# A change to a kernel

A Trainium2 kernel in raw Bass. Each change is traced through the code before it is run; then its result is given, and at the end why.

## The inputs

From the reference program:

~~~python
D_MODEL = 1024
BATCH = 1
SEQ = 512
DEPTH = 4
DEC_BATCH = 8
DEC_SEQ = 8
PAST_LEN = 1024
PAGE_SIZE = 128
N_MIXERS = 3
N_GMLP_LAYERS = (DEPTH + 2) // 3
N_CONV_LAYERS = (DEPTH + 1) // 3
N_MLA_LAYERS = DEPTH // 3
ALPHA = (2.0 * DEPTH) ** 0.25
BETA = (8.0 * DEPTH) ** -0.25
LN_EPS = 1e-5
RMS_EPS = 1e-6
GMLP_DIM = 2 * D_MODEL
GMLP_GROUPS = 8
GMLP_CHUNK = 128
CONV_WIDTH = 31
MLA_HEADS = 8
MLA_Q_RANK = 384
MLA_KV_RANK = 256
MLA_NOPE = 128
MLA_ROPE = 64
MLA_V = 128
ROPE_THETA = 10000.0
Q_BLOCK = 128
MLA_SCALE = (MLA_NOPE + MLA_ROPE) ** -0.5
FFN_DIM = ((8 * D_MODEL + 3 * 256 - 1) // (3 * 256)) * 256
kernel_name = 'hybrid_gmlp_conformer_mla_adaln_deepnorm_step'
~~~

The reference program's inputs, by name, type and shape:

~~~text
x_prompt: float32 [1, 512, 1024]
x_sample: float32 [8, 8, 1024]
cache_ckv: float32 [1, 80, 128, 256]
cache_krope: float32 [1, 80, 128, 64]
state_conv: float32 [1, 8, 30, 1024]
page_table: int32 [8, 8]
c_prompt: float32 [1, 1024]
c_sample: float32 [8, 1024]
ada_w: float32 [4, 1024, 6144]
ada_b: float32 [4, 6144]
ln_mix_g: float32 [4, 1024]
ln_mix_b: float32 [4, 1024]
ln_ffn_g: float32 [4, 1024]
ln_ffn_b: float32 [4, 1024]
ffn_w_gate: float32 [4, 1024, 2816]
ffn_w_up: float32 [4, 1024, 2816]
ffn_w_down: float32 [4, 2816, 1024]
gmlp_w_in: float32 [2, 1024, 4096]
gmlp_ln_g: float32 [2, 2048]
gmlp_ln_b: float32 [2, 2048]
gmlp_w_s: float32 [2, 8, 128, 128]
gmlp_b_s: float32 [2, 8, 128]
gmlp_w_out: float32 [2, 2048, 1024]
conv_w_pw1: float32 [1, 1024, 2048]
conv_b_pw1: float32 [1, 2048]
conv_w_dw: float32 [1, 31, 1024]
conv_b_dw: float32 [1, 1024]
conv_ln_g: float32 [1, 1024]
conv_ln_b: float32 [1, 1024]
conv_w_pw2: float32 [1, 1024, 1024]
conv_b_pw2: float32 [1, 1024]
mla_w_down: float32 [1, 1024, 704]
mla_g_q: float32 [1, 384]
mla_g_kv: float32 [1, 256]
mla_w_uq: float32 [1, 384, 1536]
mla_w_uk: float32 [1, 256, 8, 128]
mla_w_uv: float32 [1, 256, 8, 128]
mla_w_o: float32 [1, 1024, 1024]
~~~

## The kernel

This version passes the check below. Parts that the changes do not touch are left out, as marked.

~~~python
from contextlib import ExitStack
import numpy as np
import concourse.bass as bass
from concourse import mybir
F32 = mybir.dt.float32
F32R = mybir.dt.float32r
I32 = mybir.dt.int32
ACT = mybir.ActivationFunctionType
ALU = mybir.AluOpType
AX = mybir.AxisListType
P = 128
D = 1024
KT = D // P
SEQ = 512
DEC_B, DEC_T = 8, 8
NS = DEC_B * DEC_T
TOK = SEQ + NS
HALF = TOK // 2
HP = SEQ - HALF
TT = 5
DEPTH = 4
NC = 1 + DEC_B
# ... lines 23 to 30 left out
HEADS, NOPE, ROPE, VD = 8, 128, 64, 128
QR, KVR = 384, 256
DOWN = QR + KVR + ROPE
PAGES, PAGE = 8, 128
PAST = PAGES * PAGE
R = HEADS * DEC_T
ALPHA = (2.0 * DEPTH) ** 0.25
LN_EPS, RMS_EPS = 1e-5, 1e-6
SCALE = (NOPE + ROPE) ** -0.5
NEG = -1e30
UNIT = 1024
SLOTS, BANKS = 5, 4
# ... lines 43 to 49 left out
    last = 4 + (l % 3 == 0)
    return {5: 3, 9: 4, 13: 4, 17: last}, 8 - last
def ada_behind(l, m):
    return ada_groups(l)[0].get(m, 0) if l < DEPTH else 0
def ada_used_by(l, m):
    return ADA_FIRST + sum(n for t, n in ada_groups(l)[0].items() if t <= m)
def ada_ring(l):
# ... lines 57 to 62 stand in the diff
FULL = SAMPLES + DEC_B * (CTX + DEC_T)
XW = SEQ + QT * (TG - 1)
class Tally:
    def __init__(self, start=0):
        self.n = start
    def up(self, k=1):
        self.n += k
        return self.n
# ... lines 71 to 81 left out
def trunk(nc, A, O):
    ctx = ExitStack()
    with ctx:
        def sem(name):
            return ctx.enter_context(nc.semaphore(name))
# ... lines 87 to 94 left out
        def sb(name, shape, dt=F32):
# ... lines 96 to 110 left out
        ident = sb("ident", [P, P])
# ... lines 112 to 124 left out
        pt_sb = sb("pt_sb", [1, DEC_B * PAGES], I32)
# ... lines 126 to 209 left out
        sp_ = at("sp_", [P, PAST + P], F32, qr_at)
        spT = at("spT", [P, PAGES + 1, P], F32, qr_at + size([P, PAST + P]))
        qas = sp3("qas", [P, 2, DEC_B, HEADS, DEC_T])
        mk = Place(kn_at, size([P, HEADS, SEQ]), "mla-kn")
        pgrT = mk("pgrT", [P, PAST])
        scx = mk("scx", [P, KVR])
# ... lines 216 to 222 left out
        smask = ml("smask", [P, DEC_B // 2, P])
        cmask = ml("cmask", [P, P])
        att = ml("att", [P, 4, 8])
        satt = ml("satt", [P, 8])
# ... lines 227 to 235 left out
        pgT = ms("pgT", [P, 2, 2, PAST])
        pgrs = [ms("pgr0", [P, PAGES, 2, ROPE])]
# ... lines 238 to 253 left out
        pgs = (pg_a, pg_b, pg_c)
# ... lines 255 to 263 left out
        pb = ctx.enter_context(nc.psum_tensor("pb", [P, 8, 512], F32))
        const_in = sem("const_in")
        const_made = sem("const_made")
        raw_full = [sem(f"raw_full{i}") for i in range(SLOTS)]
# ... lines 268 to 277 left out
        acc_ready = sem("acc_ready")
        acc_free = sem("acc_free")
        aux_ready = sem("aux_ready")
        aux_free = sem("aux_free")
# ... lines 282 to 339 left out
        nm_ready = sem("nm_ready")
        sc_free = sem("sc_free")
        p_ready = sem("p_ready")
        pt_ready = sem("pt_ready")
        pt_copied = sem("pt_copied")
        mask_in = sem("mask_in")
# ... lines 346 to 351 stand in the diff
        yt_ready = sem("yt_ready")
        yt_copied = sem("yt_copied")
        mv_ready = sem("mv_ready")
        sd_ready = sem("sd_ready")
        rs_ready = sem("rs_ready")
# ... lines 357 to 363 left out
        def per_row(t, e, m):
            r = t[:, e % RING_T, m, :]
            return r[:, 0:1], r[:, 1:NC].unsqueeze(2).to_broadcast([P, DEC_B, DEC_T])
        def bt(ap):
            return ap.rearrange("p (b t) -> p b t", b=DEC_B)
        def full_s(ap):
            return ap[:, SAMPLES:].rearrange("p (b t) -> p b t", b=DEC_B)
# ... lines 371 to 384 left out
        DCH = ((0, 256), (256, 256), (512, 192))
        class Plan:
# ... lines 387 to 394 left out
            def product(self, n, *done):
                self.products += n
                for u in done:
                    self.freed[u] = self.products
        plan = Plan()
# ... lines 400 to 403 left out
        def plan_down_norm(w, k0, kt, by_half=False):
# ... lines 405 to 435 left out
        def plan_conv(l):
            j = l // 3
            for m in range(KT):
# ... lines 439 to 445 left out
                else:
                    plan.product(3, us[0])
                    plan.product(1, us[1])
                plan.mark[l, m] = len(plan.srcs)
            plan_down_norm(A["conv_w_pw2"][j], 0, KT, by_half=True)
        def plan_mla(l):
            j = l // 3
            wd, wq = A["mla_w_down"][j], A["mla_w_uq"][j]
            for c, (c0, n) in enumerate(DCH):
                us = [plan.unit(wcols(wd, 4 * kh, 4 * kh + 4, c0, n)) for kh in range(2)]
                first_two(c, us)
            wr = wq.rearrange("(k p) (h n) -> k p h n", p=P, h=HEADS)
            for c in range(2):
                u = plan.unit(*[wr[k, :, 4 * c:4 * c + 4, NOPE:] for k in range(3)])
                plan.product(TT, u)
            for h in range(HEADS):
                u = plan.unit(wcols(wq, 0, 3, h * (NOPE + ROPE), NOPE))
                plan.product(2, u)
                if h:
                    plan.product(1)
            plan.product(1)
# ... lines 467 to 473 stand in the diff
            for n, (first, count) in enumerate(GU):
                for m in range(first, first + count):
                    if m == 1:
                        continue
                    us = [plan.unit(wcols(w, 0, KT, (m + e) * P, P)) for e in range(2 if m == 0 else 1) for w in (wg, wu)]
                    if m == 0:
                        plan.product(4)
                        for u in us:
                            plan.product(1, u)
                        m = 1
                    else:
                        plan.product(3, us[0])
                        plan.product(1, us[1])
                    plan.mark[l, "m", m] = len(plan.srcs)
                if n < 2:
                    plan_down_all(wd, first, count)
                    plan.mark[l, "d", n] = len(plan.srcs)
            plan_down_norm(wd, GU[2][0], GU[2][1])
            plan.mark[l, "end"] = len(plan.srcs)
        plan.product(2 * TT)
        for l in range(DEPTH):
            (plan_gmlp, plan_conv, plan_mla)[l % 3](l)
            plan.mark[l, "mix"] = len(plan.srcs)
            plan_ffn(l)
        N_UNITS = len(plan.srcs)
        landed = []
# ... lines 500 to 506 stand in the diff
        tail_banks = {}
        def tail_rows(tt):
            return P if tt < TT - 1 else NS
        def first_order(n_blocks):
# ... lines 511 to 517 left out
        ada_b = A["ada_b"].rearrange("l (m c) -> (l m) c", c=P)
        loads = [
            (ident[:], A["c_ident"]),
# ... lines 521 to 523 left out
        for n, name in enumerate(("ln_mix_g", "ln_mix_b", "ln_ffn_g", "ln_ffn_b")):
            loads.append((stage[32 * n:32 * n + 32, 2, :], A[name].rearrange("l (m c) -> (l m) c", c=P)))
        row = 0
# ... lines 527 to 531 left out
        def _(sp):
            for dst, src in loads[0::2]:
                sp.dma_start(dst, src).then_inc(const_in, 16)
            U = Tally()
            def load_to(end):
                while U.n < end:
                    u = U.n
                    s = u % SLOTS
                    if u >= SLOTS:
                        sp.wait_ge(acc_ready, plan.freed[u - SLOTS])
                    at_ = 0
                    for src in plan.srcs[u]:
                        words = src.shape[1] * src.shape[2]
                        sp.dma_start(w_raw[:, s, at_:at_ + words].rearrange("p (k n) -> p k n", k=src.shape[1]), src
                                     ).then_inc(raw_full[s], 16)
                        at_ += words
                    U.up()
            AP = Tally(KT)
            def ada_to(l, end):
                while AP.n < ADA_PAIRS * l + min(ada_ring(l) if l else ADA_PAIRS, end):
                    p = AP.n - ADA_PAIRS * l
                    g, k = divmod(p, KT)
                    if l == 0:
                        buf, full, _, free = ada_place(p)
# ... lines 556 to 560 left out
                    sp.dma_start(buf.unsqueeze(1), wcols(A["ada_w"][l], k, k + 1, g * 2048, 2048)).then_inc(full, 16)
# ... lines 562 to 572 left out
            def ffn(l):
# ... lines 574 to 584 left out
                else:
                    load_to(plan.mark[l, "mix"])
                    for n, name in enumerate(("ln_ffn_g", "ln_ffn_b")):
                        sp.dma_start(fgb[:, n], A[name][l].partition_broadcast(P)).then_inc(fgb_in, 16)
# ... lines 589 to 592 left out
            for l in range(DEPTH):
# ... lines 594 to 610 left out
                elif l % 3 == 1:
                    conv_in = plan.mark[l, KT - 1]
                    load_to(conv_in + 3)
                    sp.wait_ge(acc_ready, plan.freed[conv_in - 1])
                    ada_conv_to(l, 20)
                    load_to(conv_in + 5)
                    ada_conv_to(l, 24)
                    a_n.up(16)
                else:
                    load_to(plan.mark[l, "q"] - HEADS)
                    sp.wait_ge(d_ready, 1 + TT)
                    sp.dma_start(uv0[:], A["mla_w_uv"][j].rearrange("(c p) h v -> p c (h v)", p=P)
                                 ).then_inc(uv_full, 16)
                    sp.dma_start(cmask[:], A["c_causal"]).then_inc(mask_in, 16)
                    pairs = A["c_smask"].rearrange("r (p b) c -> b r p c", b=2)
                    for b in range(2):
                        sp.dma_start(smask[R * b:R * (b + 1)], pairs[b]).then_inc(mask_in, 16)
                    load_to(plan.mark[l, "q"])
                    sp.wait_ge(pt_in, 16)
                    sp.wait_ge(vt_free, 8)
                    for p in range(DEC_B // 2):
# ... lines 632 to 649 stand in the diff
                ffn(l)
                a_n.up(2 * FFN // P)
            def y_rows(tt, cols):
                dst = (O["y_prompt"][0, tt * P:(tt + 1) * P, cols] if tt < TT - 1
                       else O["y_sample"].rearrange("b t d -> (b t) d")[:, cols])
                sp.dma_start(dst, yt[0:tail_rows(tt), tt, cols]).then_inc(y_out, 16)
# ... lines 656 to 676 left out
        def _(pool):
# ... lines 678 to 695 left out
            def conv(l):
                for m in range(KT):
# ... lines 698 to 706 left out
                    nc.gpsimd.tensor_tensor(prods[m % 2][:], win, one(wdT, m).unsqueeze(1).unsqueeze(1)
                                            .to_broadcast([P, DEC_B, DEC_T, CW]), ALU.mult).then_inc(prod_ready, 1)
# ... lines 709 to 712 left out
                    if m == 3:
                        pool.wait_ge(xa_ready, 16 * (2 * l + 1))
                        xs = xa[:, :, SEQ:].rearrange("p m (b t) -> p m b t", b=DEC_B)
                        nc.gpsimd.tensor_tensor(xs, xs, gbw[:, :, 1:NC].unsqueeze(3)
                                                .to_broadcast([P, KT, DEC_B, DEC_T]), ALU.add).then_inc(bias_in, 1)
            for l in range(DEPTH):
                if l % 3 == 1:
                    conv(l)
                elif l % 3 == 2:
# ... lines 722 to 727 left out
                    pool.wait_ge(pg_used, 3)
# ... lines 729 to 737 left out
        def _(pe):
# ... lines 739 to 755 left out
            def mm(out, lhsT, rhs, start, stop):
                return nc.tensor.matmul(out, lhsT, rhs, start=start, stop=stop)
            def ada_pair(p, first, end, conv_bank=None):
# ... lines 759 to 765 left out
                if l == 0:
                    buf, full, count, _ = ada_place(pl)
# ... lines 768 to 797 left out
            def acc_bank():
                pe.wait_ge(acc_free, G.n + 1)
                return G.n % BANKS
            def aux_bank():
                pe.wait_ge(aux_free, X.n + 1)
                return BANKS + X.n % BANKS
            def product(out, ks, w_at, parts, w_moves=False):
                return part_product(out, ks, w_at, parts, True, True, w_moves)
# ... lines 806 to 838 left out
            def transposes(parts):
                b = aux_bank()
                for n, (c0, src) in enumerate(parts):
                    rows, cols = src.shape
                    last = nc.tensor.transpose(pb[0:cols, b, c0:c0 + rows], src, ident[0:rows, 0:rows])
                last.then_inc(aux_ready, 1)
                X.up()
# ... lines 846 to 869 left out
            def two_banks(t, h):
                banks = []
# ... lines 872 to 1188 left out
            def mla(l):
# ... lines 1190 to 1223 left out
                for k in range(3):
                    for tt in range(TT):
                        rows = (ckv[:, tt, k * P:(k + 1) * P] if k < 2
# ... lines 1227 to 1237 left out
                def absorb(h):
# ... lines 1239 to 1243 left out
                    last.then_inc(acc_ready, 1)
# ... lines 1245 to 1264 left out
                pe.wait_ge(aux_free, X.n + BANKS)
# ... lines 1266 to 1269 left out
                pe.wait_ge(acc_free, G.n + BANKS)
# ... lines 1271 to 1273 left out
                pe.wait_ge(aux_free, X.n + BANKS)
# ... lines 1275 to 1293 left out
                def contexts(n):
                    qb, h = divmod(n, HEADS)
                    pe.wait_ge(pt_copied, n + 1)
                    pe.wait_ge(acc_free, G.n + BANKS - 1)
                    for kb in range(qb + 1):
                        last = mm(pb[:, n % 2, 0:P], vtok[:, kb, h * P:(h + 1) * P], pT[:, n % 2, kb, :],
                                  kb == 0, kb == qb)
                    last.then_inc(acc_ready, 1)
# ... lines 1302 to 1313 left out
                        scores(i + 2)
                    for n in (2 * i, 2 * i + 1):
                        contexts(n)
                pe.wait_ge(sc_free, NA)
                pe.wait_ge(pt_copied, NA)
# ... lines 1319 to 1349 stand in the diff
                                mm(pair_rows(b, n, k1 - k0), qas[:, c, 2 * p + n].rearrange("p h t -> p (h t)"), k,
                                   c == 0, False)
                        for n in range(2):
                            rows = slice(ROPE * n, ROPE * (n + 1))
# ... lines 1354 to 1364 stand in the diff
                    if p + 1 < PAIRS:
                        turn_pages(p + 1)
                    else:
# ... lines 1368 to 1398 stand in the diff
                        G.up()
                AR.up(16)
                down_norm(KT, by_half=True, between=last_samples, early=early)
            for l in range(DEPTH):
                (gmlp, conv, mla)[l % 3](l)
                for n, (first, count) in enumerate(GU):
# ... lines 1405 to 1413 left out
        def _(act):
            fn = nc.scalar.activation
            G, Q, SV, VNA, KA, LA = Tally(), Tally(), Tally(), Tally(), Tally(), Tally()
            for dst, src in loads[1::2]:
                act.dma_start(dst, src).then_inc(const_in, 16)
            act.dma_start(x_in[:, 0:4, :], A["x_prompt"][0].rearrange("(t p) d -> p t d", p=P)).then_inc(x_full, 16)
            act.dma_start(x_in[0:NS, 4, :], A["x_sample"].rearrange("b t d -> (b t) d")).then_inc(x_full, 16)
            for p in range(KT):
                buf, loaded, _, _ = ada_place(p)
                act.dma_start(buf.unsqueeze(1), wcols(A["ada_w"][0], p, p + 1, 0, 2048)).then_inc(loaded, 16)
# ... lines 1424 to 1429 left out
            def square(m0, m1, h):
                act.wait_ge(y_ready, YR.up())
                fn(sq[:, m0:m1, half_cols(h)], xa[:, m0:m1, half_cols(h)], ACT.Square).then_inc(sq_ready, 1)
# ... lines 1433 to 1438 left out
            def deviation(t, h):
                b_mean, b_sq = stat_banks[t, h]
                act.wait_ge(mean_ready, MN.up())
                fn(sqt[:, h, :], pb[:, b_mean, 0:HALF], ACT.Square).then_inc(sq_ready, 1)
                act.wait_ge(var_ready, SV.up())
                fn(pb[:, b_sq, 0:HALF], pb[:, b_sq, 0:HALF], ACT.Sqrt, bias=epsl[:, 0:1]).then_inc(std_ready, 1)
            def apply(t, early, loads=None):
                for h in range(2):
# ... lines 1447 to 1451 left out
                    for g in range(2):
# ... lines 1453 to 1455 left out
                        for i in range(4):
# ... lines 1457 to 1459 left out
                            for dst in (hf[:, g, i, 0:w], h_hi[:, m, h * HALF:h * HALF + w]):
                                last = fn(dst, xa[:, m, h * HALF:h * HALF + w], ACT.Identity,
                                          scale=cs[:, t % RING_T, m, 0:1], bias=cb[:, t % RING_T, m, 0:1])
# ... lines 1463 to 1470 left out
            def residuals(t):
                act.wait_ge(h_ready, 4 * (t + 1))
                for h in range(2):
                    for m in range(KT):
                        fn(xa[:, m, half_cols(h)], xa[:, m, half_cols(h)], ACT.Identity,
                           scale=ag[:, t, m:m + 1], bias=ab[:, t, m:m + 1]).then_inc(xa_ready, 1)
            def final():
                def copy_out(n, tt, q):
                    rows = tail_rows(tt)
# ... lines 1480 to 1487 left out
                def standard(out, rows, tt, cols):
                    fn(out, yt[0:rows, tt, cols], ACT.Identity, scale=rs[0:rows, tt:tt + 1],
                       bias=nmr[0:rows, tt:tt + 1]).then_inc(xh_ready, 1)
# ... lines 1491 to 1498 left out
                for tt in range(2, TT):
                    rows = tail_rows(tt)
# ... lines 1501 to 1534 left out
            def gmlp(l):
# ... lines 1536 to 1549 left out
                def normalise_v(g):
# ... lines 1551 to 1555 left out
                    for tt in range(TT):
                        last = fn(vn[:, g % 2, tt, :], v_sb[:, tt, g * 256:(g + 1) * 256], ACT.Identity,
                                  scale=vrs[:, tt:tt + 1], bias=vnb[:, tt:tt + 1])
# ... lines 1559 to 1593 left out
            def conv(l):
# ... lines 1595 to 1600 left out
                def spread(m):
# ... lines 1602 to 1604 left out
                    for q in range(QT):
                        src = full[QC * q:QC * (q + 1), m % 3, 0:XW]
                        src = bass.AP(tensor=src.tensor, offset=src.offset, ap=[src.ap[0], [1, QT], [1, XW]])
                        dst = x4[:, m % 2, q]
# ... lines 1609 to 1625 left out
                for h in range(2):
                    for m in range(KT):
# ... lines 1628 to 1632 left out
                        for dst in (hf[:, g, i, :], a_hi[:, m, half_cols(h)]):
                            last = fn(dst, yc[:, m, half_cols(h)], ACT.Silu,
                                      scale=par[:, C_CG + m:C_CG + m + 1], bias=par[:, C_CB + m:C_CB + m + 1])
# ... lines 1636 to 1640 left out
            def mla_loads():
                act.dma_start(rtab[:], A["c_rope"]).then_inc(mla_in, 16)
                act.dma_start(gqk[:, 0:QR], A["mla_g_q"][0].partition_broadcast(P)).then_inc(mla_in, 16)
                act.dma_start(gqk[:, QR:], A["mla_g_kv"][0].partition_broadcast(P)).then_inc(mla_in, 16)
# ... lines 1645 to 1648 left out
            def mla(l):
# ... lines 1650 to 1652 left out
                def square_sums(n, width, c0, tts):
# ... lines 1654 to 1659 left out
                    fn(part_, part_, ACT.Sqrt, scale=1.0 / width, bias=epsl[:, 1:2]).then_inc(ssq_ready, 1)
                square_sums(0, QR, 0, range(TT))
                for q in range(4):
                    act.wait_ge(uk_ready, q + 1)
                    fn(ukT[:, 2 * q:2 * q + 2, :].rearrange("p h c -> p (h c)"),
                       pb[:, BANKS + (turn_at[0] + q) % BANKS, :], ACT.Copy).then_inc(aux_free, 1)
                square_sums(1, KVR, QR, range(4))
                square_sums(1, KVR, QR, range(4, TT))
                for k in range(3):
                    act.wait_ge(kt_ready, k + 1)
                    fn(ckvT[:, k, 0:SEQ] if k < 2 else krT[:, 0:SEQ], pb[:, k, :], ACT.Copy).then_inc(kt_copied, 1)
                fn(ckvT[:, :, SEQ:], pb[:, 3, 0:2 * P].rearrange("p (k t) -> p k t", k=2)[:, :, NS:], ACT.Copy
                   ).then_inc(kt_copied, 1)
                fn(krT[:, SEQ:], pb[:, 3, 2 * P + NS:3 * P], ACT.Copy).then_inc(kt_copied, 1)
# ... lines 1674 to 1682 left out
                for n in range(HEADS):
                    act.wait_ge(kvt_ready, n + 1)
                    fn(kn[:, n, :],
                       pb[:, BANKS + (expand_at[0] + n) % BANKS, :], ACT.Copy).then_inc(aux_free, 1)
                def values(tt, banks):
                    for q, b in enumerate(banks):
                        act.wait_ge(kvt_ready, HEADS + 2 * tt + q + 1)
                        fn(vtok[:, tt, q * 512:(q + 1) * 512], pb[:, b, :], ACT.Copy).then_inc(vt_free, 1)
# ... lines 1691 to 1693 left out
                def expo(n):
                    N = (n // HEADS + 1) * P
                    act.wait_ge(nm_ready, n + 1)
                    if n >= 4:
                        act.wait_ge(pt_ready, n - 3)
                    fn(pexp[:, n % 4, 0:N], pb[:, SCORE_BANKS[n % 4], 0:N], ACT.Exp, scale=SCALE,
                       bias=att[:, n % 4, 0:1], accum_out=att[:, n % 4, 1:2])
# ... lines 1701 to 1707 left out
                for n in range(NA):
                    N = (n // HEADS + 1) * P
                    act.wait_ge(pt_ready, n + 1)
                    if n >= 2:
                        act.wait_ge(acc_ready, G.n - 1)
                    fn(pT[:, n % 2, :, :].rearrange("p k q -> p (k q)")[:, 0:N], pb[:, 6 + n % 2, 0:N], ACT.Copy
                       ).then_inc(pt_copied, 1)
                    G.up()
# ... lines 1716 to 1734 stand in the diff
                G.up(4)
            firsts = (gmlp_first, conv_first, mla_first)
            apply(0, firsts[0])
            for l in range(DEPTH):
                (gmlp, conv, mla)[l % 3](l)
                apply(2 * l + 1, first_gates)
                for n, (first, count) in enumerate(GU):
# ... lines 1742 to 1751 left out
        def _(dve):
# ... lines 1753 to 1755 left out
            def aux():
                dve.wait_ge(aux_ready, XR.up())
                b = BANKS + X.n % BANKS
                X.up()
                return b
# ... lines 1761 to 1764 left out
            dve.sem_inc(acc_free, BANKS)
            dve.sem_inc(aux_free, BANKS)
            dve.sem_inc(a_ready, 8)
            for n in range(2):
                dve.sem_inc(vo_done[n], 16)
# ... lines 1770 to 1774 left out
            for c0, rows in ((C_ADA, P), (C_ADA + P, DEPTH * ADA_M - P), (C_LN, P), (C_PW1, C_END - C_PW1)):
                v.tensor_copy(par[:, c0:c0 + rows], pb[:, aux(), 0:rows]).then_inc(aux_free, 1)
            dve.drain().then_inc(coef_ready, 1)
            for tt in range(TT):
                n = P if tt < 4 else NS
                for q in range(2):
                    dve.wait_ge(acc_ready, G.n + 1)
                    v.tensor_copy(xa[:, 4 * q:4 * q + 4, tt * P:tt * P + n],
                                  pb[:, G.n % BANKS, :].rearrange("p (m t) -> p m t", m=4)[:, :, 0:n]
                                  ).then_inc(acc_free, 1)
# ... lines 1785 to 1787 left out
            def ln_rows(kind, l):
                c0 = C_LN + 32 * kind + KT * l
                return par[:, c0:c0 + KT]
            AC, PR = Tally(), Tally()
            def ada_copy():
                dve.wait_ge(ada_used, PR.n)
                v.tensor_copy(ada_row[:], pb[:, BANKS + X.n % BANKS, :]).then_inc(aux_free, 1)
                X.up()
                dve.drain().then_inc(ada_copied, 1)
            def ada_part():
                dve.wait_ge(ada_used, PR.n)
                v.tensor_copy(ada_row[:], pb[:, BANKS + X.n % BANKS, :]).then_inc(aux_free, 1)
                X.up()
            def ada_rest(l):
                dve.drain()
                dve.wait_ge(ada_used, PR.up(ada_groups(l)[1]))
                v.tensor_tensor(ada_row[:], ada_row[:], pb[:, BANKS + X.n % BANKS, :], ALU.add).then_inc(aux_free, 1)
                X.up()
                dve.drain().then_inc(ada_copied, 1)
            def ada_coefs(l, g):
                def add(dst, e):
# ... lines 1809 to 1813 left out
                def scaled(t):
                    n = t % 2
                    tr = t % RING_T
                    if t:
                        gain, bias = [ln_rows(2 * (1 - n) + e, l - 1 + n).unsqueeze(2).to_broadcast([P, KT, NC])
# ... lines 1819 to 1830 left out
                bk = aux()
# ... lines 1832 to 1852 left out
            def add_norm(e, m, h):
# ... lines 1854 to 1860 left out
                last_ = v.scalar_tensor_tensor(out=y, in0=ps[:, 0:w], scalar=gp, in1=y, op0=ALU.mult, op1=ALU.add)
                if h:
                    dve.drain()
                    ys = one(xa, m, slice(SEQ, TOK))
                    last_ = v.tensor_tensor(ys, ys, ps[:, HP:HALF], ALU.add)
# ... lines 1866 to 2185 left out
            def conv(l):
# ... lines 2187 to 2219 left out
                def taps(m, more):
# ... lines 2221 to 2226 left out
                    if m:
                        dve.wait_ge(ysq_ready, m)
                        for acc, y in ((s_sum, yc[:, m - 1, :]), (s_sq, sqy[:, (m - 1) % 2, :])):
                            last_ = v.tensor_tensor(acc[:], acc[:], y, ALU.add)
# ... lines 2231 to 2238 left out
                    for dst, n, c0 in ((st_p, CTX, 0), (st_s, NS, P)):
                        last_ = v.tensor_copy(dst[:, m * P:(m + 1) * P], pb[0:n, b, c0:c0 + P])
# ... lines 2241 to 2279 left out
            def down_tokens(c, tt):
                c0, n = DCH[c]
                dve.wait_ge(acc_ready, G.n + 1)
                if tt == TT - 1:
                    ps, dst = pb[:, G.n % BANKS, 0:n], dtok[:, tt, c0:c0 + n]
# ... lines 2285 to 2294 left out
            def mla(l):
                half = ROPE // 2
                sample_pairs(h_both_d)
                def scale_queries():
# ... lines 2299 to 2302 left out
                    for tt in range(TT):
                        last_ = v.scalar_tensor_tensor(out=dtok[:, tt, 0:QR], in0=dtok[:, tt, 0:QR],
# ... lines 2305 to 2377 left out
                def evac_q(h, hf_):
                    dve.wait_ge(acc_ready, G.n + 1)
                    v.tensor_copy(qn[:, h, half_cols(hf_)], pb[:, G.n % BANKS, 0:HALF]).then_inc(acc_free, 1)
                    G.up()
                def evac_absorbed(h):
                    dve.wait_ge(acc_ready, G.n + 1)
                    v.tensor_copy(qas[:, :, :, h, :], pb[:, G.n % BANKS, 0:2 * NS]
                                  .rearrange("p (c b t) -> p c b t", c=2, b=DEC_B)).then_inc(acc_free, 1)
# ... lines 2386 to 2397 left out
                for q in range(4):
                    v.tensor_copy(qrT[:, q, 0:SEQ], pb[:, aux(), :]).then_inc(aux_free, 1)
                    ps = pb[:, aux(), NS:P]
                    for n in range(2):
                        for hh in range(2):
                            last_ = v.tensor_copy(
                                qrs[ROPE * n:ROPE * (n + 1), :, 2 * q + hh, :],
                                ps[ROPE * hh:ROPE * (hh + 1)].rearrange("p (a b t) -> p b a t", b=2, t=DEC_T)[:, n])
                    last_.then_inc(aux_free, 1)
                dve.wait_ge(mask_in, 48)
                NA = 4 * HEADS
                def maxima(n):
# ... lines 2410 to 2417 left out
                    v.tensor_scalar(att[:, n % 4, 0:1], att[:, n % 4, 3:4], -SCALE, None, ALU.mult
                                    ).then_inc(nm_ready, 1)
                def scale_rows(n):
# ... lines 2421 to 2424 left out
                    v.tensor_scalar(pexp[:, n % 4, 0:N], pexp[:, n % 4, 0:N], att[:, n % 4, 2:3], None, ALU.mult
                                    ).then_inc(p_ready, 1)
                def evac_context(n):
                    qb, h = divmod(n, HEADS)
                    dve.wait_ge(acc_ready, G.n + 1)
                    v.tensor_copy(qn[:, h, qb * P:(qb + 1) * P], pb[:, n % 2, 0:P]).then_inc(acc_free, 1)
# ... lines 2431 to 2435 left out
                for i in range(NA // 2):
# ... lines 2437 to 2439 left out
                    if i:
                        for n in (2 * i - 2, 2 * i - 1):
                            evac_context(n)
                    if i + 2 < NA // 2:
                        for n in (2 * i + 4, 2 * i + 5):
# ... lines 2445 to 2495 stand in the diff
                          ).then_inc(acc_free, 1)
                    dve.drain().then_inc(a_ready, 8)
                    G.up()
                dve.wait_ge(kv_out, 64)
                down_norm(2 * l, ffn_first, by_half=True, between=sample_values)
            for t in range(1, 2 * DEPTH):
                l, n = divmod(t, 2)
                v.tensor_scalar(ag[:, t, :], ln_rows(2 * (1 - n), l - 1 + n), ALPHA, None, ALU.mult)
                v.tensor_scalar(ab[:, t, :], ln_rows(2 * (1 - n) + 1, l - 1 + n), ALPHA, None, ALU.mult)
# ... lines 2505 to 2539 left out
def constants():
# ... lines 2541 to 2543 left out
    row = np.arange(HEADS * DEC_T) % DEC_T
    col = np.arange(P) - NS
    smask = np.full((HEADS * DEC_T, DEC_B, P), NEG, f)
# ... lines 2547 to 2559 left out
def kernel(**inputs):
# ... lines 2561 to 2564 left out
    feeds, A, O = {}, {}, {}
    for name, a in arrays.items():
        feeds["in_" + name] = a
        A[name] = nc.dram_tensor("in_" + name, a.shape, mybir.dt.from_np(a.dtype), kind="ExternalInput").ap()
    for name, shape in OUTS_.items():
        O[name] = nc.dram_tensor("out_" + name, shape, F32, kind="ExternalOutput").ap()
# ... lines 2571 to 2573 left out
~~~

## The check

Each version is built for the chip and then run in the instruction-level simulator with its race detector on. The run must end, and the outputs must be finite and agree with the reference within bounds. A version can fail by a data race, a semaphore race, a deadlock, NaN or inf, wrong values, a read of memory that it has not written, or a refusal by the build. The simulator fills memory that was never written with NaN and refuses most reads of bytes that still belong to an earlier tile. The race detector takes semaphore waits and drains, with what follows from them, as order. Queue order serves between TensorE's matmuls and transposes, except in the row-tile case below; on another engine it does not order a compute instruction's write after an earlier compute instruction's read, whatever the distance. It also counts as data races, when nothing orders them, two engines on one PSUM bank and 32-partition quadrant, reads included; two matmuls from different row tiles of one tiling mode into one bank and quadrant; and two Pool instructions in which different Q7 cores both read or both write the same 16 partitions, the cores being counted from each operand's start partition. A wait on an engine's compute instruction covers its earlier compute instructions. Most reads of SBUF or PSUM bytes last written under another tensor's name are refused, padding included.

## Change 1, to the kernel above

~~~diff
--- before.py
+++ after.py
@@ -57,6 +57,9 @@
     return 16 if l % 3 == 1 else ADA_PAIRS
 RING_T = 4
 SCORE_BANKS = (4, 5, 2, 3)
+PAIRS = DEC_B // 2
+TURNS = 10
+ACT_TURNS = (0, 6, 7)
 C_ADA, C_LN, C_PW1, C_DW, C_CG, C_CB, C_PW2, C_C = 0, 192, 320, 336, 344, 352, 360, 368
 C_END = C_C + NC * KT
 SAMPLES = CTX + SEQ + 2
@@ -346,6 +349,17 @@
         pt_in = sem("pt_in")
         pg_full = [sem(f"pg_full{i}") for i in range(3)]
         pg_used = sem("pg_used")
+        pages_turned = sem("pages_turned")
+        turns_act = sem("turns_act")
+        turns_dve = sem("turns_dve")
+        ss_ready = sem("ss_ready")
+        sp_ready = sem("sp_ready")
+        sp_turned = sem("sp_turned")
+        spt_act = sem("spt_act")
+        spt_dve = sem("spt_dve")
+        ctx_ready = sem("ctx_ready")
+        ctx_turned = sem("ctx_turned")
+        ctxs_done = sem("ctxs_done")
         se_ready = sem("se_ready")
         uv_full = sem("uv_full")
         fgb_in = sem("fgb_in")
@@ -467,7 +481,7 @@
             plan.mark[l, "q"] = len(plan.srcs)
             plan.product(4 * HEADS)
             plan.mark[l, "contexts"] = plan.products
-            plan.product(5 * DEC_B + 1)
+            plan.product(1)
             plan_down_norm(A["mla_w_o"][j], 0, KT, by_half=True)
         def plan_ffn(l):
             wg, wu, wd = A["ffn_w_gate"][l], A["ffn_w_up"][l], A["ffn_w_down"][l]
@@ -500,7 +514,17 @@
         for u in range(N_UNITS):
             landed.append(16 * len(plan.srcs[u]) + (landed[u - SLOTS] if u >= SLOTS else 0))
         block = ctx.enter_context(nc.Block())
-        score_banks = {}
+        def turns_of(p, by_act):
+            return [TURNS * p + i for i in range(TURNS) if (i in ACT_TURNS) == by_act]
+        def turn_copied(n):
+            by_act = n % TURNS in ACT_TURNS
+            done = sum((i % TURNS in ACT_TURNS) == by_act for i in range(n + 1))
+            return (turns_act if by_act else turns_dve), done
+        def turn_dst(n):
+            i = n % TURNS
+            if i >= 8:
+                return pgrT[:, (i - 8) * 512:(i - 7) * 512]
+            return pgT[:, i // 4, i // 2 % 2, i % 2 * 512:(i % 2 + 1) * 512]
         expand_at = []
         turn_at = []
         stat_banks = {}
@@ -632,18 +656,19 @@
                         if p == 2:
                             sp.wait_ge(acc_ready, plan.mark[l, "contexts"])
                         if p >= 3:
-                            load_to(plan.mark[l, "q"] + SLOTS)
                             sp.wait_ge(pg_used, p - 2)
                         for b in range(2):
-                            for g in range(PAGES):
-                                n = (2 * p + b) * PAGES + g
-                                page = sp.value_load(pt_sb[0:1, n:n + 1], min_val=0,
-                                                     max_val=A["cache_ckv"].shape[1] - 1)
+                            n = (2 * p + b) * PAGES
+                            _, pages = nc.values_load_multi_w_load_instructions(
+                                pt_sb[0:1, n:n + PAGES], engines=[mybir.EngineType.SP], min_val=0,
+                                max_val=A["cache_ckv"].shape[1] - 1)
+                            for g, page in enumerate(pages):
                                 sp.dma_start(pgs[p % 3][:, b, g, :].unsqueeze(1), A["cache_ckv"][j, bass.ds(page, 1)]
                                              .rearrange("a p c -> p a c")).then_inc(pg_full[p % 3], 16)
                                 sp.dma_start(pgrs[p % 3][:, g, b, :].unsqueeze(1), A["cache_krope"][j, bass.ds(page, 1)]
                                              .rearrange("a p c -> p a c")).then_inc(pg_full[p % 3], 16)
-                    sp.wait_ge(nm_ready, 4 * HEADS + DEC_B // 2)
+                    load_to(plan.mark[l, "q"] + SLOTS)
+                    sp.wait_ge(nm_ready, 4 * HEADS + PAIRS)
                     sp.dma_start(uv[:], A["mla_w_uv"][j].rearrange("(c p) h v -> p c (h v)", p=P)
                                  ).then_inc(uv_full, 16)
                     a_n.up(16)
@@ -1319,31 +1344,23 @@
                 pe.wait_ge(acc_free, G.n + BANKS)
                 def turn_pages(p):
                     pe.wait_ge(pg_full[p % 3], 16 * 32 * (p // 3 + 1))
-                    for n in range(2):
-                        for c in range(2):
-                            for q in range(2):
-                                b = acc_bank()
-                                for i in range(4):
-                                    last = nc.tensor.transpose(pb[:, b, i * P:(i + 1) * P],
-                                                               pgs[p % 3][:, n, 4 * q + i, c * P:(c + 1) * P], ident[:])
-                                last.then_inc(acc_ready, 1)
-                                G.up()
-                    for q in range(2):
-                        b = acc_bank()
+                    for n in range(TURNS * p, TURNS * (p + 1)):
+                        if n >= BANKS:
+                            pe.wait_ge(*turn_copied(n - BANKS))
+                        q, c, b = n % TURNS % 2, n % TURNS // 2 % 2, n % TURNS // 4
                         for i in range(4):
-                            last = nc.tensor.transpose(pb[:, b, i * P:(i + 1) * P], pgrs[p % 3][:, 4 * q + i, :, :]
-                                                       .rearrange("p n r -> p (n r)"), ident[:])
-                        last.then_inc(acc_ready, 1)
-                        G.up()
+                            rows = (pgs[p % 3][:, b, 4 * q + i, c * P:(c + 1) * P] if b < 2
+                                    else pgrs[p % 3][:, 4 * q + i, :, :].rearrange("p n r -> p (n r)"))
+                            last = nc.tensor.transpose(pb[:, n % BANKS, i * P:(i + 1) * P], rows, ident[:])
+                        last.then_inc(pages_turned, 1)
                 def pair_rows(bank, n, width):
                     return pb[R * n:R * (n + 1), bank, 0:width]
                 def sample_scores(p):
-                    pe.wait_ge(acc_free, G.n + BANKS)
-                    score_banks[p] = []
+                    pe.wait_ge(turns_act, len(ACT_TURNS) * (p + 1))
+                    pe.wait_ge(turns_dve, (TURNS - len(ACT_TURNS)) * (p + 1))
                     for q in range(3):
                         k0, k1 = (q * 512, (q + 1) * 512) if q < 2 else (TOK - P, TOK)
-                        b = aux_bank()
-                        score_banks[p].append(b)
+                        b = BANKS + q
                         for c in range(2):
                             for n in range(2):
                                 k = pgT[:, n, c, k0:k1] if q < 2 else ckvT[:, c, k0:k1]
@@ -1354,11 +1371,13 @@
                             k = pgrT[rows, k0:k1] if q < 2 else krT[rows, k0:k1]
                             last = mm(pair_rows(b, n, k1 - k0), qrs[rows, p].rearrange("p h t -> p (h t)"), k,
                                       False, True)
-                        last.then_inc(aux_ready, 1)
-                        X.up()
-                def turn_context():
-                    transposes([(c * P, scx[:, c * P:(c + 1) * P]) for c in range(2)])
-                PAIRS = DEC_B // 2
+                        last.then_inc(ss_ready, 1)
+                def turn_context(p):
+                    pe.wait_ge(pg_used, p + 1)
+                    for c in range(2):
+                        last = nc.tensor.transpose(pb[:, 7, KVR + c * P:KVR + (c + 1) * P], scx[:, c * P:(c + 1) * P],
+                                                   ident[:])
+                    last.then_inc(ctx_turned, 1)
                 turn_pages(0)
                 for p in range(PAIRS):
                     sample_scores(p)
@@ -1368,31 +1387,33 @@
                         early = take_units(1)
                         half_product(early[0], KT, 0, (a_hi, a_lo), a_waits=AR.n)
                     if p:
-                        pe.wait_ge(aux_free, context)
-                        turn_context()
-                    pe.wait_ge(aux_free, X.n + BANKS - (1 if p else 0))
-                    for q in range(2):
-                        transposes([(i * P, sp_[:, (4 * q + i) * P:(4 * q + i + 1) * P]) for i in range(4)])
-                    transposes([(0, sp_[:, PAST:])])
-                    pe.wait_ge(aux_free, X.n + BANKS)
-                    b = aux_bank()
+                        turn_context(p - 1)
+                    for q in range(3):
+                        pe.wait_ge(sp_ready, 3 * p + q + 1)
+                        for i in range(4 if q < 2 else 1):
+                            g = 4 * q + i
+                            c0 = i * P if q < 2 else P
+                            last = nc.tensor.transpose(pb[:, BANKS + q, c0:c0 + P], sp_[:, g * P:(g + 1) * P], ident[:])
+                        last.then_inc(sp_turned, 1)
                     for g in range(PAGES + 1):
+                        if g == 0:
+                            pe.wait_ge(spt_act, p + 1)
+                        elif g % 4 == 0:
+                            pe.wait_ge(spt_dve, 2 * p + g // 4)
                         for n in range(2):
-                            last = mm(pair_rows(b, n, KVR), spT[:, g, R * n:R * (n + 1)],
+                            last = mm(pair_rows(7, n, KVR), spT[:, g, R * n:R * (n + 1)],
                                       pgs[p % 3][:, n, g, :] if g < PAGES else ckv[:, 4, :], g == 0, g == PAGES)
-                    last.then_inc(aux_ready, 1)
-                    X.up()
-                    context = X.n + BANKS
+                    last.then_inc(ctx_ready, 1)
                 def last_samples(m):
                     if m == 1:
-                        pe.wait_ge(aux_free, context)
-                        turn_context()
+                        turn_context(PAIRS - 1)
                     elif m == 2:
-                        pe.wait_ge(aux_free, X.n + BANKS)
                         pe.wait_ge(uv_full, 32)
                         b = acc_bank()
                         for h in range(HEADS):
                             for c in range(2):
+                                if h == 0 and c == 0:
+                                    pe.wait_ge(ctxs_done, 1)
                                 last = mm(pb[:, b, h * NS:(h + 1) * NS], uv[:, c, h * P:(h + 1) * P], ctxs[:, c, h, :],
                                           c == 0, c == 1)
                         last.then_inc(acc_ready, 1)
@@ -1716,19 +1737,29 @@
                     if n % 2 and n + 4 < NA:
                         expo(n + 3)
                         expo(n + 4)
-                for p in range(DEC_B // 2):
+                def copy_turns(turns):
+                    for n in turns:
+                        act.wait_ge(pages_turned, n + 1)
+                        fn(turn_dst(n), pb[:, n % BANKS, :], ACT.Copy).then_inc(turns_act, 1)
+                copy_turns(turns_of(0, True))
+                for p in range(PAIRS):
                     if p == 2:
                         act.wait_ge(pg_used, 2)
                         for q in range(4):
                             hs = slice(2 * q, 2 * q + 2)
                             fn(a_hi[:, hs, 0:SEQ], qn[:, hs, 0:SEQ], ACT.Copy).then_inc(ah_ready, 1)
+                    turns = turns_of(p + 1, True) if p + 1 < PAIRS else []
+                    copy_turns(turns[:1])
                     act.wait_ge(nm_ready, NA + p + 1)
                     for q in range(3):
                         k0, k1 = (q * 512, (q + 1) * 512) if q < 2 else (PAST, PAST + P)
-                        fn(sp_[:, k0:k1], pb[:, score_banks[p][q], 0:k1 - k0], ACT.Exp, scale=SCALE,
-                           bias=satt[:, 0:1], accum_out=satt[:, 1 + q:2 + q])
+                        fn(sp_[:, k0:k1], pb[:, BANKS + q, 0:k1 - k0], ACT.Exp, scale=SCALE,
+                           bias=satt[:, 0:1], accum_out=satt[:, 1 + q:2 + q]).then_inc(sp_ready, 1)
                     act.drain().then_inc(se_ready, 1)
-                G.up(5 * DEC_B + 1)
+                    copy_turns(turns[1:])
+                    act.wait_ge(sp_turned, 3 * p + 1)
+                    fn(spT[:, 0:4, :].rearrange("p g r -> p (g r)"), pb[:, BANKS, :], ACT.Copy).then_inc(spt_act, 1)
+                G.up(1)
                 KA.up(16)
                 down_norm()
             def mla_first():
@@ -2445,51 +2476,50 @@
                             maxima(n)
                 for n in (NA - 2, NA - 1):
                     evac_context(n)
-                def evac_pages():
-                    for dst in [pgT[:, n, c, q * 512:(q + 1) * 512] for n in range(2) for c in range(2)
-                                for q in range(2)] + [pgrT[:, q * 512:(q + 1) * 512] for q in range(2)]:
-                        dve.wait_ge(acc_ready, G.n + 1)
-                        v.tensor_copy(dst, pb[:, G.n % BANKS, :]).then_inc(acc_free, 1)
-                        G.up()
+                def copy_turns(turns):
+                    for n in turns:
+                        dve.wait_ge(pages_turned, n + 1)
+                        v.tensor_copy(turn_dst(n), pb[:, n % BANKS, :]).then_inc(turns_dve, 1)
                 def evac_sample_context(p):
-                    bk = aux()
+                    dve.wait_ge(ctx_turned, p + 1)
                     for c in range(2):
-                        last_ = v.tensor_copy(
+                        v.tensor_copy(
                             ctxs[:, c, :, 2 * DEC_T * p:2 * DEC_T * (p + 1)]
                             .rearrange("p h (b t) -> p h b t", b=2),
-                            pb[:, bk, c * P:(c + 1) * P].rearrange("p (b h t) -> p h b t", b=2, h=HEADS))
-                    last_.then_inc(aux_free, 1)
-                evac_pages()
-                PAIRS = DEC_B // 2
+                            pb[:, 7, KVR + c * P:KVR + (c + 1) * P].rearrange("p (b h t) -> p h b t", b=2, h=HEADS))
+                copy_turns(turns_of(0, False))
                 for p in range(PAIRS):
-                    banks = [aux() for _ in range(3)]
-                    assert banks == score_banks[p]
-                    m_ = pb[:, banks[2], 0:P]
-                    v.tensor_tensor(m_, m_, smask[:, p, :], ALU.add)
-                    dve.drain()
                     for q in range(3):
-                        v.reduce_max(satt[:, 5 + q:6 + q], pb[:, banks[q], 0:512 if q < 2 else P], AX.X)
+                        dve.wait_ge(ss_ready, 3 * p + q + 1)
+                        row = pb[:, BANKS + q, 0:512 if q < 2 else P]
+                        if q == 2:
+                            v.tensor_tensor(row, row, smask[:, p, :], ALU.add)
+                            dve.drain()
+                        v.reduce_max(satt[:, 5 + q:6 + q], row, AX.X)
                     dve.drain()
                     v.reduce_max(satt[:, 4:5], satt[:, 5:8], AX.X)
                     dve.drain()
                     v.tensor_scalar(satt[:, 0:1], satt[:, 4:5], -SCALE, None, ALU.mult).then_inc(nm_ready, 1)
-                    if p + 1 < PAIRS:
-                        evac_pages()
+                    turns = turns_of(p + 1, False) if p + 1 < PAIRS else []
+                    copy_turns(turns[:5])
                     dve.wait_ge(se_ready, p + 1)
-                    dve.sem_inc(aux_free, 3)
                     v.reduce_sum(satt[:, 4:5], satt[:, 1:4], AX.X)
                     dve.drain()
                     v.reciprocal(satt[:, 4:5], satt[:, 4:5])
                     dve.drain()
+                    copy_turns(turns[5:])
                     if p:
                         evac_sample_context(p - 1)
-                    for q in range(2):
-                        v.tensor_copy(spT[:, 4 * q:4 * q + 4, :].rearrange("p g r -> p (g r)"), pb[:, aux(), :]
-                                      ).then_inc(aux_free, 1)
-                    v.tensor_copy(spT[:, 8, :], pb[:, aux(), 0:P]).then_inc(aux_free, 1)
-                    v.tensor_scalar(scx[:], pb[:, aux(), 0:KVR], satt[:, 4:5], None, ALU.mult).then_inc(aux_free, 1)
+                    dve.wait_ge(sp_turned, 3 * p + 2)
+                    v.tensor_copy(spT[:, 4:8, :].rearrange("p g r -> p (g r)"), pb[:, BANKS + 1, :]
+                                  ).then_inc(spt_dve, 1)
+                    dve.wait_ge(sp_turned, 3 * p + 3)
+                    v.tensor_copy(spT[:, 8, :], pb[:, BANKS + 2, P:2 * P]).then_inc(spt_dve, 1)
+                    dve.wait_ge(ctx_ready, p + 1)
+                    v.tensor_scalar(scx[:], pb[:, 7, 0:KVR], satt[:, 4:5], None, ALU.mult)
                     dve.drain().then_inc(pg_used, 1)
                 evac_sample_context(PAIRS - 1)
+                dve.drain().then_inc(ctxs_done, 1)
                 def sample_values():
                     dve.wait_ge(acc_ready, G.n + 1)
                     split(a_hi[:, :, SEQ:], a_lo[:, :, SEQ:], pb[:, G.n % BANKS, :].rearrange("p (h t) -> p h t", h=HEADS)
~~~

### Trace

1. The hunks, in order.
- Constants `PAIRS` = 4, `TURNS` = 10, `ACT_TURNS` = (0, 6, 7).
- Eleven new semaphores, `pages_turned` to `ctxs_done`.
- `plan.product(41)` becomes `plan.product(1)`: the `acc_ready` count.
- Helpers `turns_of`, `turn_copied`, `turn_dst` (`pgT`, `pgrT`); `score_banks` goes.
- SP: eight page indices per load call; `load_to(q + SLOTS)` moves behind the page loop.
- PE `turn_pages`: banks `n % 4`, `pages_turned`; `sample_scores`: banks 4, 5, 6.
- PE `ss_ready`; `turn_context` writes bank 7, columns 256:512.
- PE: `sp_` transposes into banks 4 to 6; context matmuls into bank 7, columns 0:256; `ctxs_done` wait.
- ACT: three turn copies per pair, `sp_ready`, `spT[:, 0:4]`, `G.up(1)`.
- DVE: seven turn copies per pair; `evac_sample_context` reads bank 7; the `aux` calls go.

2. Do the tallies still agree? The 40 page products leave the plan (41 to 1), PE (`G.up()` in `turn_pages`), ACT (`G.up(1)`) and DVE (`evac_pages`). Per pair, the old PE made 3 + 3 + 1 + 1 = 8 `aux_ready` increments. The old DVE made 8 `aux()` calls and 3 + 2 + 1 + 1 + 1 = 8 `aux_free` increments. All are removed on both sides. 40 and 32 are multiples of 4, so later bank numbers do not shift.

3. Turn indices. For i = 0, PE has b=0, c=0, q=0 and `turn_dst` is `pgT[:, 0, 0, 0:512]`. For i = 7, b=1, c=1, q=1 and `pgT[:, 1, 1, 512:1024]`. For i = 9, b=2 selects `pgrs` pages 4 to 7 and `pgrT[:, 512:1024]`. All ten destinations are written under their own names before `sample_scores(0)`, which waits for `turns_act` 3 and `turns_dve` 7. ACT reading PSUM and writing fp32 SBUF is legal.

4. Banks 0 to 3. Turns 0 to 3 follow `pe.wait_ge(acc_free, G.n + BANKS)`. Turn 4 (bank 0) waits `turn_copied(0)` = (`turns_act`, 1). Turn 10 (bank 2) waits `turn_copied(6)` = (`turns_act`, 2). Turn 19 (bank 3) waits `turn_copied(15)` = (`turns_dve`, 12). Each bank has one reader per turn and the next write waits for it. Can a copy overwrite `pgT` under the scores of pair p? It waits for `pages_turned`, raised by a later PE instruction, which covers those matmuls. Before the early `half_product`, `sample_scores(3)` has waited for 12 and 28, so all 40 copies are done.

5. Is there a cycle? In trip 0, PE turn 14 needs turn 10, which ACT copies as `turns[:1]` ahead of its exps. Turns 15 to 19 need DVE turns 11 to 15, which are `turns[:5]`, issued after `nm_ready` and before the `se_ready` wait. ACT copies 16 and 17 after its drain; DVE copies 18 and 19. In trip 2, ACT waits for `pg_used` 2, which needs `ctx_ready` 2, which needs `spt_act` 2, issued in ACT's trip 1. Turn 30 needs `pg_full[0]` at 1024, and SP issues those loads after `pg_used` 1. The moved `load_to` still precedes SP's `nm_ready` 36 wait, so the early unit arrives. Every wait can be met.

6. Banks 4 to 6. For p = 0 the scores follow `sc_free` and `pt_copied` at `NA`. DVE reads bank 4+q after `ss_ready` 3p+q+1; the mask add on bank 6 is drained before its `reduce_max`. ACT reads after `nm_ready`, which covers DVE's reads. PE transposes into bank 4+q after `sp_ready` 3p+q+1. ACT copies bank 4 after `sp_turned` 3p+1; DVE copies banks 5 and 6 (columns 128:256, matching `c0 = P`) after 3p+2 and 3p+3. Scores of p+1 follow the waits `spt_act` p+1 and `spt_dve` 2p+2 at g = 8, which hand the three banks back.

7. `satt`, `sp_`, `spT`, `scx`. `reduce_sum` rewrites `satt[:, 4:5]` after `se_ready`, which follows ACT's wait on the `nm_ready` instruction that read it. The exps of p+1 rewrite `sp_` and `satt[:, 1:4]` behind `nm_ready`, itself behind `ss_ready`. `spT` writes wait for `sp_turned`, later on PE than the previous context matmuls. `scx` is rewritten after `ctx_ready` p+1, later on PE than `turn_context(p - 1)`.

8. Bank 7, the transposes. `turn_context(p)` has `pe.wait_ge(pg_used, p + 1)`, raised by the drain after `tensor_scalar(scx[:], pb[:, 7, 0:KVR], ...)` and after the previous `evac_sample_context`. The PE write into columns 256:512 therefore follows both DVE reads. The later `start=True` at g = 0 clears written-bits, not data, as the Trainium skill, "PSUM — Partial Sum Buffer", states, so the transposed values stay readable.

9. Bank 7, the context matmuls. In trip 1, DVE runs `evac_sample_context(0)`: `dve.wait_ge(ctx_turned, 1)`, then two copies from `pb[:, 7, 256:512]` over all 128 partitions. The old `last_.then_inc(aux_free, 1)` is gone, and so is the old `pe.wait_ge(aux_free, X.n + BANKS)` before the context group. Does anything order PE's `mm(pair_rows(7, n, KVR), ...)` at g = 0 after these copies? PE's waits since `turn_context(0)`:
- `sp_ready` 4, 5, 6: ACT exps, behind `nm_ready` 34, which DVE raises before the evacuation.
- `spt_act` 2: ACT's copy, behind `sp_turned` 4 and `pages_turned` 27 and 28, all from PE.
- Earlier, `turn_pages(2)` waits for DVE only up to turn 25, the end of `turns[:5]`, and `pg_used` 1 belongs to trip 0.

The first wait that covers the evacuation is `spt_dve` 3, at g = 4. The eight matmuls of g = 0 to 3 write bank 7, partitions 0:64 and 64:128, with no order against DVE's reads of the same bank and quadrants. The columns are disjoint, but the same skill page states that a different address in one bank and quadrant still collides, and the check counts it as a data race. Trip 2 repeats it with `spt_act` 3 and `spt_dve` 5. Trip 0 has no evacuation and is clean.

10. The tail. `turn_context(3)` waits for `pg_used` 4; the `ctxs` matmuls wait for `ctxs_done`, a drain after the last copies. `aux_free` no longer records the release of bank 7; whether `down_norm` takes that bank before `ctxs_done` depends on lines left out.

11. SP. `pgs[0]` is refilled for p = 3 after `pg_used` 1, which follows `ctx_ready` 1. Increments stay 32 × 16 per pair. On `values_load_multi_w_load_instructions`, and on an increment attached to an activation with `accum_out`, the Trainium skill does not say; the semaphore total against the 256 on the core, of which some are reserved, cannot be formed.

12. Weighing. Counts, indices and progress hold (steps 2 to 8). The fault of step 9 is a missing order in printed lines, present on every schedule, first at pair 1. It ranks above the possible later conflict of step 10. A refusal by the build would come earlier, but no printed line shows one. The forecast is a data race on PSUM bank 7 between PE's context matmuls and DVE's `evac_sample_context(0)`.

Verdict before the run: it fails with a data race (chance of passing: 6 in 100).

### Result

The version failed with a data race.

~~~text
PsumBankConflict: PSUM bank conflict (core 0): PE WRITE(pb) and the earlier DVE READ(pb) both use PSUM bank 7, partitions 0-31, and nothing orders them: the earlier instruction is DVE instruction #1579 and engine PE is only synchronized with DVE instructions through #1573.
Prior Instruction I-33865 : DVE TensorCopy out=[dt.float32@ctxs_138_set+512:[[1024, 128], [64, 8], [1, 16]]] in=[dt.float32@pb_set+3968:[[4096, 128], [8, 8], [64, 2], [1, 8]]] 
Current Instruction I-17652 :  PE Matmult wait:S[spt_act]>=2 out=[dt.float32@pb_set+3584:[[4096, 64], [1, 256]]] in=[dt.float32@pg_b_164_set:[[4096, 128], [1, 256]], dt.float32@spT_134_set:[[1152, 128], [1, 64]]] start_tensor_calc=True stop_tensor_calc=False tile_size=(128, 64) tile_position=(0, 0) 
~~~

## Trying a fix

Step 9 found this: the PE matmul waiting `spt_act` 2, into bank 7 from column 0, meets DVE TensorCopy #1579, a `ctxs` copy of `evac_sample_context(0)`, while PE covers DVE only through #1573. The `spt_dve` wait of g = 4 must come at g = 0.

~~~diff
--- before.py
+++ after.py
@@ -1399,4 +1399,5 @@
                         if g == 0:
                             pe.wait_ge(spt_act, p + 1)
+                            pe.wait_ge(spt_dve, 2 * p + 1)
                         elif g % 4 == 0:
                             pe.wait_ge(spt_dve, 2 * p + g // 4)
~~~

DVE raises `spt_dve` 2p+1 after both copies of `evac_sample_context(p - 1)`, so every context matmul follows them, in pairs 1 to 3 alike. That increment needs only `sp_turned` 3p+2, which PE has already raised, so no cycle forms. No count or memory changes. What remains is a hidden fault in the tail, where `down_norm` may take bank 7 through `aux_free`, or an unseen limit of the build. Both look less likely than a pass. Chance of passing: 77 in 100.

The patched version passed the check.

The pass confirms the missing order, for this build and simulator; the patched version was not run on a chip. The patch cures the fault but adds more order than needed: the matmuls of g = 0 to 3 now also wait for DVE's copy into `spT[:, 4:8, :]`, pair 0 included, where no evacuation precedes.

"must come at g = 0" is too strong: a `ctxs_done` increment on each evacuation's last copy, awaited at g = 0 with count p, would also give the order, if the `ctxs_done` wait in `last_samples` were raised from 1 to cover the last evacuation. "needs only `sp_turned` 3p+2" is false: DVE's program order also puts `se_ready` p+1, its `pages_turned` waits and, for p > 0, `ctx_turned` p before it. None needs the waiting PE group, so no cycle forms. The `down_norm` worry guessed at left-out lines.

## Why change 1 failed

The rule, in the check and in the Trainium skill, "PSUM — Partial Sum Buffer": two engines on one bank and quadrant must be ordered, whatever the columns. Before the change, `last_.then_inc(aux_free, 1)` after the evacuation and `pe.wait_ge(aux_free, X.n + BANKS)` before the context group gave that order.

On a chip, an overlap in time raises `PSUM_COLLISION` (status 1004) and can give the reader wrong data; not run.

The trace in hindsight. Step 9 decided it, and it holds. The run reached the simulator, which settles step 11's doubts about the build: it accepted `values_load_multi_w_load_instructions`, the increment on the `accum_out` activation and the semaphore total. Step 10 rested on left-out lines of `down_norm`. The patched version likewise records no `aux_free` release of bank 7, and the check reported nothing there. That doubt closes for the simulator on that version only; the failing version stopped before the tail.

To carry over. When a ring of PSUM banks with release semaphores is replaced by fixed banks, and two results share one bank in disjoint columns, find for each access to that bank and quadrant the order, by a wait or what follows from one, that covers every earlier read or write there by another engine.
